# A change to a kernel

A Trainium2 kernel in raw Bass. Each change is traced through the code before it is run; then its result is given, and at the end why.

## The inputs

From the reference program:

~~~python
D_MODEL = 1024
BATCH = 1
SEQ = 1024
DEPTH = 2
DEC_BATCH = 8
DEC_SEQ = 16
PAST_LEN = 1024
CHUNK = 64
N_EVEN = (DEPTH + 1) // 2
N_ODD = DEPTH // 2
EPS = 1e-6
CONV_W = 4
NEG_INF = -1e30
LRU_WIDTH = D_MODEL // 2
LRU_HEADS = 8
LRU_BLOCK = LRU_WIDTH // LRU_HEADS
LRU_C = 8.0
HEAD_DIM = 64
ATT_HEADS = (D_MODEL // 2) // HEAD_DIM
ATT_KV_HEADS = 2
ATT_GROUP = ATT_HEADS // ATT_KV_HEADS
WINDOW = 128
ROT_DIM = HEAD_DIM // 4
ROPE_THETA = 500000.0
ATT_WIDTH = ATT_HEADS * HEAD_DIM
KV_WIDTH = ATT_KV_HEADS * HEAD_DIM
EVEN_IN = 2 * LRU_WIDTH + ATT_WIDTH + 2 * KV_WIDTH + ATT_WIDTH
EVEN_MIX = LRU_WIDTH + ATT_WIDTH
EVEN_SPLITS = (LRU_WIDTH, 2 * LRU_WIDTH, 2 * LRU_WIDTH + ATT_WIDTH,
               2 * LRU_WIDTH + ATT_WIDTH + KV_WIDTH, 2 * LRU_WIDTH + ATT_WIDTH + 2 * KV_WIDTH)
GDN_DK = 128
GDN_DV = 128
GDN_HEADS = D_MODEL // GDN_DV
GDN_KW = GDN_HEADS * GDN_DK
GDN_VW = GDN_HEADS * GDN_DV
GDN_CONV_CH = 2 * GDN_KW + GDN_VW
~~~

The reference program's inputs, by name, type and shape:

~~~text
x_prompt: float32 [1, 1024, 1024]
x_sample: float32 [8, 16, 1024]
state_lru_conv: float32 [1, 8, 3, 512]
state_lru_h: float32 [1, 8, 512]
cache_swa_k: float32 [1, 8, 128, 2, 64]
cache_swa_v: float32 [1, 8, 128, 2, 64]
state_gdn_conv: float32 [1, 8, 3, 3072]
state_gdn_s: float32 [1, 8, 8, 128, 128]
c_prompt: float32 [1, 1024]
c_sample: float32 [8, 1024]
ev_mod_w: float32 [1, 1024, 3072]
ev_mod_b: float32 [1, 3072]
ev_norm_pre: float32 [1, 1024]
ev_norm_post: float32 [1, 1024]
ev_w_in: float32 [1, 1024, 2304]
lru_conv_w: float32 [1, 4, 512]
lru_conv_b: float32 [1, 512]
lru_w_a: float32 [1, 8, 64, 64]
lru_b_a: float32 [1, 512]
lru_w_x: float32 [1, 8, 64, 64]
lru_b_x: float32 [1, 512]
lru_lambda: float32 [1, 512]
swa_sinks: float32 [1, 8]
ev_w_out: float32 [1, 1024, 1024]
od_mod_w: float32 [1, 1024, 3072]
od_mod_b: float32 [1, 3072]
od_norm_pre: float32 [1, 1024]
od_norm_post: float32 [1, 1024]
od_w_in: float32 [1, 1024, 4112]
gdn_conv_w: float32 [1, 4, 3072]
gdn_a_log: float32 [1, 8]
gdn_dt_bias: float32 [1, 8]
gdn_head_norm: float32 [1, 128]
od_w_out: float32 [1, 1024, 1024]
~~~

## The kernel

This version passes the check below. Parts that the changes do not touch are left out, as marked.

~~~python
from contextlib import ExitStack
import numpy as np
import concourse.bass as bass
from concourse import mybir
F32 = mybir.dt.float32
ALU = mybir.AluOpType
ACT = mybir.ActivationFunctionType
AX = mybir.AxisListType
P = 128
D = 1024
KT = D // P
SEQ, NS, DS = 1024, 8, 16
NT = SEQ // P + 1
TOK = NT * P
NC = TOK // 3
LW = 512
LM = LW // P
H = 8
HD = 64
TAPS = 4
PRE = TAPS - 1
UW = PRE + SEQ + NS * (PRE + DS)
UC = UW - PRE
US = PRE + SEQ
EPS = 1e-6
NEG = -1e30
WIN = 128
def wait(eng, sem, value):
    eng.wait_ge(sem, value)
    if not isinstance(value, int):
        eng.sem_inc(PASSED[eng.engine], 1)
PASSED = {}
BA_GROUPS = 4
GROUPS, GB = 12, 9
def _places():
    plan = []
    for batches, levels, steps, lo, hi, (start, level, step, end) in (
            (2, 6, 12, 0, 8 * GB, ([12, 4, 8], [6, 6, 0], 4, [8, 4])),
            (1, 3, 4, 8 * GB, 8 * GROUPS, ([4, 2, 4], [1, 1, 0], 1, [3, 1]))):
        weights = (start + (level * levels)[:3 * levels - (levels == 6)] + [step] * steps + end) * batches
        ends = [lo + (hi - lo) * sum(weights[:i + 1]) // sum(weights) for i in range(len(weights))]
        spans = list(zip([lo] + ends, ends))
        n = len(spans) // batches
        plan += [spans[i * n:(i + 1) * n] for i in range(batches)]
    return plan
PLACES = _places()
def ended(b, place):
    lo, hi = PLACES[b][place]
    return [g for g in range(GROUPS) if lo < 8 * g + 8 <= hi]
def ended_before(b, place, back):
    while place < back:
        if b == 0:
            return []
        b -= 1
        place += len(PLACES[b])
    return ended(b, place - back)
class Count:
    def __init__(self, eng, sem):
        self.eng, self.sem, self.n, self.base = eng, sem, 0, 0
        self.last = sem, 0
    def mark(self, ins):
        self.n += 1
        self.last = self.sem, self.base + self.n
        return ins.then_inc(self.sem, 1)
    def tell(self, ins, sem, value):
        self.last = sem, value
        return ins.then_inc(sem, 1)
    def sync(self):
        wait(self.eng, *self.last)
def tiles(eng, count, n, body):
    c0 = count.n if count else 0
    body(0)
    if count:
        per = count.n - c0
    with eng.Fori(1, n) as i:
        if count:
            count.base = (i - 1) * per
        body(i)
    if count:
        count.base = 0
        count.n = c0 + n * per
# ... lines 82 to 97 left out
def past(t, n):
    return not isinstance(t, int) or t >= n
def bc(ap, axis, n):
    a = ap.unsqueeze(axis)
    shape = list(a.shape)
    shape[axis] = n
    return a.broadcast_to(shape)
def encoder(nc, I, O):
    ctx = ExitStack()
    with ctx:
        sem_made = {}
        def sem(name):
            if name not in sem_made:
                sem_made[name] = ctx.enter_context(nc.semaphore(name))
            return sem_made[name]
        ARENA = 53100
        mem = ctx.enter_context(nc.sbuf_tensor("mem", [P, ARENA], F32))
        psum = ctx.enter_context(nc.psum_tensor("psum", [P, 8, 512], F32))
        at = [0]
        def take(*shape):
            n = int(np.prod(shape))
            ap = mem[:, at[0]:at[0] + n]
            at[0] += n
            assert at[0] <= ARENA, at[0]
            if len(shape) > 1:
                names = "abcd"[:len(shape)]
                ap = ap.rearrange(f"p ({' '.join(names)}) -> p {' '.join(names)}",
                                  **{k: s for k, s in zip(names[1:], shape[1:])})
            return ap
        HT = take(KT, TOK)
        YT = take(KT, TOK)
# ... lines 129 to 136 left out
        X = take(NT, D)
        x_end = at[0]
        def tok(ap, t):
            return ap[:, :, bass.ds(t * P, P)]
# ... lines 141 to 152 left out
        UA = take(LM, UW)
# ... lines 154 to 169 left out
        kc, vc = take(NS, P), take(NS, P)
        amask = take(2, 2 * WIN)
        smask = take(NS, 2 * WIN)
# ... lines 173 to 176 left out
        SS = take(8, 2 * WIN)
        PT = take(2, 4, P)
        qT = take(4, P)
        kT, V = take((NT + 1) * P), take(NT + 1, P)
        kw, vw = take(2 * P), take(2, P)
        mx, m2, nm, es, den, d2, rd = (take(8) for _ in range(7))
# ... lines 183 to 185 left out
        CV = take(3, UW)
        TH1 = take(UW)
        zt = take(2, NC)
        SQJ = take(P)
        HN = take(1)
# ... lines 191 to 198 left out
        KN, KNT, KD, VB = take(4, P), take(4, P), take(4, P), take(4, P)
        EA, EQ, UM, LV = take(4, P), take(4, P), take(4, P), take(2, 4, P)
        XI, YI, WI, OO, ON = take(4, P), take(4, P), take(4, P), take(4, P), take(4, P)
        RR, VN, QE, SP = take(P), take(P), take(P), take(P)
        SS1 = take(NS, P)
        VM = take(NS, P)
        KQ = take(2, P)
        KQS = take(2, P)
        hc_at = at[0]
        HC = take(5, NT)
        CA = take(5, NT, H)
        EG = take(H, 16)
        MU = take(2, 2, P)
        LM1 = take(7, P)
        CW = take(3 * H, TAPS)
# ... lines 214 to 225 left out
        XT = take(2, D)
        x1_dram = nc.dram_tensor("x1_dram", (P, NT, D), F32, kind="Internal").ap()
        row_dram = nc.dram_tensor("row_dram", (H, 2, TOK), F32, kind="Internal").ap()
        eg_dram = nc.dram_tensor("eg_dram", (H, 16), F32, kind="Internal").ap()
        block = ctx.enter_context(nc.Block())
        B = lambda b: psum[:, b, :]
        def knt(b, i):
            return KNT[:, i] if b < 2 else KQ[:, 0]
        @block.sync
        def _(sp):
# ... lines 236 to 238 left out
            def mod_rows(l):
                sp.dma_start(sel[0:9], I["sel"]).then_inc(sem("modb_in"), 16)
                sp.dma_start(modb[0:9], I["modb"][l:l + 1, :].broadcast_to([9, 3 * D])
                             ).then_inc(sem("modb_in"), 16)
                sp.dma_start(npost[0:9], I["npost"][l:l + 1, :].broadcast_to([9, D])
                             ).then_inc(sem("modb_in"), 16)
            def mod_loads(l, n):
                if n >= 2:
                    sp.wait_ge(sem("mod_mm"), 6 * l + n - 1)
                sp.dma_start(mw[:, n % 2], I["modw"][l, n]).then_inc(sem(f"mw_in{n % 2}"), 16)
# ... lines 249 to 265 left out
            def gate_loads(m):
                for q in range(2):
                    if isinstance(m, int) and m == 0:
                        sp.wait_ge(sem("xa_mm"), 3 * (3 + q))
                    else:
                        sp.wait_ge(sem("g_mm"), 6 * m + 3 * q - 3)
                    sp.dma_start(w0[:, q], I["w0"][bass.ds(m * 2 + (4 + q), 1)]
                                 .rearrange("a p k c -> p (a k) c")).then_inc(sem(f"w0_in{q}"), 16)
                if not (isinstance(m, int) and m == 0):
                    sp.wait_ge(sem("l_mm"), 6 * m)
                sp.dma_start(gw, I["gw"][bass.ds(m, 1)].rearrange("a p k c -> p (a k) c")
                             ).then_inc(sem("gw_in"), 16)
# ... lines 278 to 280 left out
            sp.wait_ge(sem("hist0"), 2 * LM)
            sp.dma_start(amask, I["amask"]).then_inc(sem("att_in"), 16)
            sp.dma_start(smask.rearrange("p s k -> p (s k)"),
                         I["smask"].broadcast_to([P, NS * 2 * WIN])).then_inc(sem("att_in"), 16)
            sp.dma_start(rope, I["rope"]).then_inc(sem("att_in"), 16)
            sp.dma_start(kc, I["kc"]).then_inc(sem("att_in"), 16)
            sp.dma_start(vc, I["vc"]).then_inc(sem("att_in"), 16)
            sp.dma_start(sinkP, I["sinkP"].broadcast_to([P, 8])).then_inc(sem("att_in"), 16)
# ... lines 289 to 314 left out
            def weights(h, m):
                sp.dma_start(wr[:, m], I["w1"][bass.ds(h * 4 + m, 1)]
                             .rearrange("a p k c -> p (a k) c")).then_inc(sem(f"w1_in{m}"), 16)
            def rows(h):
                sp.dma_start(rowb.rearrange("p a t -> p (a t)"),
                             row_dram[bass.ds(h, 1)].rearrange("a q t -> a (q t)")
                             .broadcast_to([P, 2 * TOK])).then_inc(sem("rowb_in"), 16)
# ... lines 322 to 380 left out
            def residual(t, slot, turn):
                if not (isinstance(turn, int) and turn == 0):
                    wait(sp, sem(f"y_out{slot}"), 16 * turn)
                sp.dma_start(XT[:, slot], x1_dram[:, bass.ds(t, 1)].rearrange("p a d -> p (a d)")
                             ).then_inc(sem(f"xt_in{slot}"), 16)
            def last(t, slot, turn):
                if not (isinstance(t, int) and t == NT - 1):
                    residual(t + 1, 1 - slot, turn + slot)
                wait(sp, sem("x1_done"), NT + t + 1)
                sp.dma_start(O["y"][:, bass.ds(t, 1)].rearrange("p a d -> p (a d)"), XT[:, slot]
                             ).then_inc(sem(f"y_out{slot}"), 16)
# ... lines 392 to 399 left out
        def _(pool):
# ... lines 401 to 404 left out
            def norm(l, t, slot):
                T = l * NT + t
                st = lambda q: stat[:, 3 * slot + q:3 * slot + q + 1]
                wait(pool, sem("n_ss"), T + 1)
                c.mark(pool.tensor_scalar(st(1), st(0), 1.0 / D, EPS, ALU.mult, ALU.add))
                c.sync()
                pool.tensor_tensor(st(2), st(1), halfneg[:, 0:1], ALU.pow).then_inc(sem("n_rs"), 1)
# ... lines 412 to 414 left out
            def hist(m):
                if isinstance(m, int):
                    wait(pool, sem("xa_ev"), 12)
                    wait(pool, sem("lru_in"), 16 * 8)
                pool.tensor_copy(cb0[:, bass.ds(m, 1), 0], UA[:, bass.ds(m, 1), SEQ:SEQ + PRE]
                                 ).then_inc(sem("hist0"), 1)
                s = UA[:, m, US:].rearrange("p (s u) -> p s u", s=NS)[:, :, DS:]
                pool.tensor_copy(cb0[:, m, 1:], s).then_inc(sem("hist0"), 1)
            for m in range(LM):
                hist(m)
            def stage(t):
                if not (isinstance(t, int) and t == 0):
                    wait(pool, sem("qkv_mm"), t)
                pool.tensor_copy(hst, tok(HT, t)).then_inc(sem("hst_ready"), 1)
            def window(t):
                stage(t + 1)
                wait(pool, sem("qT_ev"), t + 1)
                if not (isinstance(t, int) and t == 0):
                    wait(pool, sem("s_mm"), 4 * t)
                pool.tensor_copy(kw, kT[:, bass.ds(t * P, 2 * P)]).then_inc(sem("kw_ready"), 1)
                if not (isinstance(t, int) and t == 0):
                    wait(pool, sem("pv_mm"), 4 * t)
                pool.tensor_copy(vw, V[:, bass.ds(t, 2)]).then_inc(sem("vw_ready"), 1)
            wait(pool, sem("g_mm"), 6 * LM)
            stage(0)
            wait(pool, sem("l_y"), LM)
            wait(pool, sem("out0"), 32)
            c.mark(pool.memset(kT[:, 0:P], 0.0))
            c.mark(pool.memset(V[:, 0], 0.0))
            c.sync()
            tiles(pool, None, NT - 1, window)
            def stationary(l, t, slot, stage_to):
                if l or past(t, 2):
                    wait(pool, sem("out_mm"), l * NT + t - 1)
                pool.tensor_copy(stage_to[:, slot], tok(YT, t)).then_inc(sem("yst_ready"), 1)
            def out(l, t, slot, stage_to):
                if not (isinstance(t, int) and t == NT - 1):
                    stationary(l, t + 1, 1 - slot, stage_to)
                st = lambda q: stat[:, 6 + 5 * slot + q:7 + 5 * slot + q]
                wait(pool, sem("o_ss"), l * NT + t + 1)
                c.mark(pool.tensor_tensor(st(2), st(0), st(1), ALU.add))
                c.sync()
                c.mark(pool.tensor_scalar(st(3), st(2), 1.0 / D, EPS, ALU.mult, ALU.add))
                c.sync()
                pool.tensor_tensor(st(4), st(3), halfneg[:, 0:1], ALU.pow).then_inc(sem("o_rs"), 1)
# ... lines 460 to 469 left out
            def hist1(h):
                wait(pool, sem("pj_ev"), 9 * h + 9)
                wait(pool, sem("cs_in"), 48 * h + 48)
                for m in range(3):
                    pool.tensor_copy(CB1[:, bass.ds(h * 3 + m, 1), 0], U1[:, m:m + 1, SEQ:US]
                                     ).then_inc(sem("hist1"), 1)
                    pool.tensor_copy(
                        CB1[:, bass.ds(h * 3 + m, 1), 1:].rearrange("p a s u -> p (a s) u"),
                        U1[:, m, US:].rearrange("p (s u) -> p s u", s=NS)[:, :, DS:]
                    ).then_inc(sem("hist1"), 1)
            def delta(h, b):
                nb = 4 if b < 2 else 1
                T = 3 * h + b
# ... lines 483 to 493 left out
                for lv in range(7 if b < 2 else 4):
                    if lv == 0:
                        wait(pool, sem("e_exp"), T + 1)
                    elif lv == 2:
                        wait(pool, sem("um_ready"), T + 1)
                    if lv >= 2:
# ... lines 500 to 514 left out
                c.tell(pool.tensor_tensor(fo[:, 0:nb], f2[:, 0:nb], halfneg[:, 0:nb], ALU.pow),
                       sem("fo_ready"), T + 1)
            def head(h, ahead=True):
                for b in range(3):
                    delta(h, b)
                if ahead:
                    hist1(h + 1)
# ... lines 522 to 529 left out
        def _(pe):
            def mm(*a, **k):
                return pe.matmul(*a, **k)
            def tr(out, in_, n=P):
                return pe.transpose(out, in_, ident[0:n, 0:n])
            def mod_chunk(l, n, slot, turn):
                pe.wait_ge(sem(f"mw_in{slot}"), 16 * (3 * l + 1) + 16 * turn)
                if l or past(n, 2):
                    pe.wait_ge(sem("mod_ev"), 6 * l - 1 + n)
                for k in range(KT):
                    i = mm(B(4 + slot)[0:9], scT[:, k], mw[:, slot, k],
                           start=(k == 0), stop=(k == KT - 1))
                i.then_inc(sem("mod_mm"), 1)
            def mod_turn(l):
                pe.wait_ge(sem("mod_row"), l + 1)
                for j in range(16):
                    tr(B(6)[:, 9 * j:9 * j + 9], modrow[0:9, j * P:(j + 1) * P], 9)
                for w in range(2):
                    for n in range(2):
                        i = mm(B(2 * w + n), sel[0:9, w],
                               modrow[0:9, 2 * D + n * 512:2 * D + (n + 1) * 512],
                               start=True, stop=True)
                i.then_inc(sem("mod_tr"), 1)
            def norm(l, t, slot):
                pe.wait_ge(sem("n_xh"), l * NT + t + 1)
                if past(t, 2):
                    pe.wait_ge(sem("n_ev"), l * NT + t - 1)
                else:
                    pe.wait_ge(sem("mod_done"), l + 1)
                for k in range(KT):
                    i = tr(B(4 + 2 * slot + k // 4)[:, (k % 4) * P:(k % 4 + 1) * P],
                           xh[:, slot, k * P:(k + 1) * P])
                i.then_inc(sem("n_tp"), 1)
# ... lines 563 to 569 left out
            def project(c, slot, sname, wait):
                for n in range(3):
                    wait(n)
                    for k in range(KT):
                        i = mm(B(slot * 3 + n)[:, 0:NC], w0[:, slot, k], HT[:, k, n * NC:(n + 1) * NC],
                               start=(k == 0), stop=(k == KT - 1))
                    i.then_inc(sem(sname), 1)
# ... lines 577 to 580 left out
            def gates(m):
                first = isinstance(m, int) and m == 0
                for q in range(2):
                    pe.wait_ge(sem(f"w0_in{q}"), 16 * m + 48)
                    project(m, q, "g_mm",
                            lambda n: pe.wait_ge(sem("xa_ev"), 6 + 3 * q + n + 1) if first
                            else pe.wait_ge(sem("g_ev"), 6 * m + 3 * q + n - 5))
                pe.wait_ge(sem("gw_in"), 16 * m + 16)
                pe.wait_ge(sem("xc_ready"), m + 1)
                for i in range(6):
                    if not first or i >= 2:
                        pe.wait_ge(sem("lz_ev"), 6 * m + i - 1)
                    mm(B(6 + i % 2)[:, 0:NC], gw[:, i // 3], xc[:, (i % 3) * NC:(i % 3 + 1) * NC],
                       start=True, stop=True).then_inc(sem("l_mm"), 1)
            tiles(pe, None, LM, gates)
            pe.wait_ge(sem("g_ev"), 6 * LM)
            pe.wait_ge(sem("lz_ev"), 6 * LM)
            pe.wait_ge(sem("wqkv_in"), 16)
            def kv(t):
                pe.wait_ge(sem("hst_ready"), t + 1)
                if not (isinstance(t, int) and t == 0):
                    pe.wait_ge(sem("qkv_ev"), t)
                for k in range(KT):
                    mm(B(1)[:, 0:256], hst[:, k], wqkv[:, k, 512:], start=(k == 0), stop=(k == KT - 1))
            def queries(t):
                for k in range(KT):
                    i = mm(B(0), hst[:, k], wqkv[:, k, 0:512], start=(k == 0), stop=(k == KT - 1))
                i.then_inc(sem("qkv_mm"), 1)
            def att(t):
                first = isinstance(t, int) and t == 0
                sample = isinstance(t, int) and t == NT - 1
                pe.wait_ge(sem("rope_done"), t + 1)
                if not first:
                    pe.wait_ge(sem("qT_ev"), t)
                    pe.wait_ge(sem("o_ev"), t)
                for j in range(4):
                    tr(B(2)[:, j * P:(j + 1) * P], QK[:, 2 * j:2 * j + 2].rearrange("p v d -> p (v d)"))
                tr(B(3)[:, 0:P], QK[:, 8:10].rearrange("p v d -> p (v d)")).then_inc(sem("qk_tp"), 1)
                if not sample:
                    kv(t + 1)
                pe.wait_ge(sem("qT_ev"), t + 1)
                if not sample:
                    pe.wait_ge(sem("kw_ready"), t + 1)
                for u in range(4):
                    if not first or u >= 2:
                        pe.wait_ge(sem("s_add"), 4 * t + u - 1)
                    for a in range(2):
                        if sample:
                            s = 2 * u + a
                            for v in range(2):
                                vs = slice(v * HD, (v + 1) * HD)
                                q = qT.rearrange("p j t -> p (j t)")[vs, s * 64:(s + 1) * 64]
                                mm(B(4 + u % 2)[vs, a * 256:a * 256 + P], q, kc[vs, s],
                                   start=True, stop=True)
                                i = mm(B(4 + u % 2)[vs, a * 256 + P:a * 256 + 256], q,
                                       kT[vs, NT * P:(NT + 1) * P], start=True, stop=True)
                        else:
                            v, j = u // 2, 2 * (u % 2) + a
                            vs = slice(v * HD, (v + 1) * HD)
                            i = mm(B(4 + u % 2)[:, a * 256:(a + 1) * 256], qT[vs, j],
                                   kw[vs], start=True, stop=True)
                    i.then_inc(sem("s_mm"), 1)
                if not sample:
                    queries(t + 1)
                    pe.wait_ge(sem("vw_ready"), t + 1)
                def turn(u):
                    pe.wait_ge(sem("p_norm"), 4 * t + u + 1)
                    if not first or u >= 2:
                        pe.wait_ge(sem("pt_ev"), 4 * t + u - 1)
                    for a in range(2):
                        for w in range(2):
                            i = tr(B(6 + u % 2)[:, (2 * a + w) * P:(2 * a + w + 1) * P],
                                   SS[:, 2 * u + a, w * P:(w + 1) * P])
                    i.then_inc(sem("pt_tp"), 1)
                def weigh(u):
                    pe.wait_ge(sem("pt_ev"), 4 * t + u + 1)
                    for a in range(2):
                        if sample:
                            s = 2 * u + a
                            for v in range(2):
                                vs = slice(v * HD, (v + 1) * HD)
                                o = B(3)[vs, s * HD:(s + 1) * HD]
                                mm(o, vc[:, s, vs], PT[:, u % 2, 2 * a, vs], start=True, stop=False)
                                i = mm(o, V[:, NT, vs], PT[:, u % 2, 2 * a + 1, vs],
                                       start=False, stop=True)
                        else:
                            v, j = u // 2, 2 * (u % 2) + a
                            o = B(3)[v * HD:(v + 1) * HD, j * P:(j + 1) * P]
                            for w in range(2):
                                i = mm(o, vw[:, w, v * HD:(v + 1) * HD], PT[:, u % 2, 2 * a + w],
                                       start=(w == 0), stop=(w == 1))
                    i.then_inc(sem("pv_mm"), 1)
                turn(0)
                for u in range(1, 4):
                    turn(u)
                    weigh(u - 1)
                weigh(3)
            kv(0)
            queries(0)
            tiles(pe, None, 7, att)
            att(7)
            att(8)
            pe.wait_ge(sem("o_ev"), NT)
            pe.wait_ge(sem("wout_in"), 32)
            def out(l, t, slot, st, w):
                T = l * NT + t
                pe.wait_ge(sem("yst_ready"), T + 1)
                if past(T, 2):
                    pe.wait_ge(sem("out_ev"), T - 1)
                for n in range(2):
                    for k in range(KT):
                        i = mm(B(2 * slot + n), st[:, slot, k], w[:, k, n * 512:(n + 1) * 512],
                               start=(k == 0), stop=(k == KT - 1))
                i.then_inc(sem("out_mm"), 1)
            def out0(t, slot, turn):
                out(0, t, slot, yst, wout)
                if not (isinstance(t, int) and t in (0, 7, 8)):
                    mod_chunk(1, t - 1, 1 - slot, turn + slot - 1)
# ... lines 699 to 704 left out
            for n in range(3):
                for k in range(KT):
                    i = mm(B(5 + n)[0:40, 0:NC], wba[:, k], HT[:, k, n * NC:(n + 1) * NC],
                           start=(k == 0), stop=(k == KT - 1))
            i.then_inc(sem("ba_mm"), 1)
            def product(h, j):
                g, k = divmod(j, KT)
                m, n = divmod(g, 3)
                if k == 0:
                    if n == 0:
                        pe.wait_ge(sem(f"w1_in{m}"), 16 * h + 16)
                    if g < 2:
                        if not (isinstance(h, int) and h == 0):
                            pe.wait_ge(sem("z_ev"), 3 * h + g - 1)
                    elif g < 11:
                        pe.wait_ge(sem("pj_ev"), 9 * h + g - 1)
                    else:
                        pe.wait_ge(sem("z_ev"), 3 * h + 1)
                i = mm(B(g % 2)[:, 0:NC], wr[:, m, k], HT[:, k, n * NC:(n + 1) * NC],
                       start=(k == 0), stop=(k == KT - 1))
                if k == KT - 1:
                    i.then_inc(sem("pj_mm"), 1)
            def delta(h, b, ahead):
                first = isinstance(h, int) and h == 0 and b == 0
                nb = 4 if b < 2 else 1
                T = 3 * h + b
                col = lambda m, i: S1[:, m, (4 * b + i) * P:(4 * b + i + 1) * P]
                at_ = lambda bk, i: B(bk)[:, i * P:(i + 1) * P]
                place = iter(range(len(PLACES[b])))
                def between():
                    for j in range(*PLACES[b][next(place)]):
                        if ahead:
                            product(h + 1, j)
                pe.wait_ge(sem("s1_ready"), 3 * h + 3)
                if not first:
                    pe.wait_ge(sem("y1_done"), T)
                for m, bk, name in ((1, 2, "tk"), (0, 3, "tq"), (2, 4, "tv")):
                    for i in range(nb):
                        x = tr(at_(bk, i), col(m, i))
                    x.then_inc(sem(name), 1)
                between()
# ... lines 746 to 793 left out
                for i in range(nb):
                    c = 9 * h + 4 * b + i
                    if b < 2:
                        pe.wait_ge(sem("st_ready"), c + 1)
                        mm(at_(6, 0), knt(b, i), SP, start=True, stop=True).then_inc(sem("ks_mm"), 1)
                        if not (first and i == 0):
                            pe.wait_ge(sem("o_ready"), c)
                        mm(at_(7, 0), col(0, i), SP, start=True, stop=True).then_inc(sem("qs_mm"), 1)
                    else:
                        pe.wait_ge(sem("ss_in"), 16 * h + 16)
# ... lines 804 to 815 left out
                    pe.wait_ge(sem("r_ready"), c + 1)
                    mm(at_(6, 1), YI[:, i], RR, start=True, stop=True).then_inc(sem("tr_mm"), 1)
                    between()
                    pe.wait_ge(sem("vn_ready"), c + 1)
                    if b < 2:
                        mm(at_(6, 2), KD[:, i], VN, start=True, stop=True).then_inc(sem("kv_mm"), 1)
                    pe.wait_ge(sem("qe_ready"), c + 1)
                    mm(at_(7, 1), EQ[:, i], VN, start=True, stop=True).then_inc(sem("o_mm"), 1)
                    if b == 2:
                        pe.wait_ge(sem("vm_ready"), h + 1)
# ... lines 826 to 836 left out
                assert not list(place)
            def head(h, ahead=True):
                for b in range(3):
                    delta(h, b, ahead)
# ... lines 841 to 857 left out
        def _(act):
# ... lines 859 to 862 left out
            def square(l, t, slot):
                if l or past(t, 1):
                    wait(act, sem("n_ss"), l * NT + t)
                act.activation(oj, X[:, bass.ds(t, 1)].rearrange("p a d -> p (a d)"), ACT.Square,
                               accum_out=stat[:, 3 * slot:3 * slot + 1]).then_inc(sem("n_ss"), 1)
            def norm(l, t, slot):
                if not (isinstance(t, int) and t == NT - 1):
                    square(l, t + 1, 1 - slot)
                wait(act, sem("n_rs"), l * NT + t + 1)
                if l or past(t, 2):
                    wait(act, sem("n_tp"), l * NT + t - 1)
                act.activation(xh[:, slot], X[:, bass.ds(t, 1)].rearrange("p a d -> p (a d)"), ACT.Copy,
                               scale=stat[:, 3 * slot + 2:3 * slot + 3]).then_inc(sem("n_xh"), 1)
# ... lines 876 to 897 left out
            def lru(m):
                first = isinstance(m, int) and m == 0
                if first:
                    wait(act, sem("l_const"), 1)
                for g in range(6):
                    wait(act, sem("g_mm"), 6 * m + g + 1)
                    if not first or g >= 2:
                        wait(act, sem("g_ev"), 6 * m + g - 1)
                    act.activation(th[:, g % 2], B(g)[:, 0:NC], ACT.Tanh, scale=0.5
                                   ).then_inc(sem("g_th"), 1)
                for i in range(6):
                    wait(act, sem("l_mm"), 6 * m + i + 1)
                    if not first and i == 0:
                        wait(act, sem("l_y"), m)
                    dst = (tr, ti)[i // 3][:, (i % 3) * NC:(i % 3 + 1) * NC]
# ... lines 913 to 925 left out
                    wait(act, sem("qk_tp"), t)
                if isinstance(t, int) and t == 0:
                    wait(act, sem("l_y"), LM)
                    wait(act, sem("out0"), 32)
                if isinstance(t, int) and t == 8:
                    wait(act, sem("kout"), 16)
                c.mark(act.activation(QK[:, 0:8].rearrange("p (j v) d -> p v j d", v=2),
                                      B(0).rearrange("p (v j d) -> p v j d", v=2, j=4), ACT.Copy))
                c.mark(act.activation(QK[:, 8:10].rearrange("p v d -> p (v d)"), B(1)[:, 0:P], ACT.Copy))
                act.activation(V[:, bass.ds(t + 1, 1)].rearrange("p a d -> p (a d)"), B(1)[:, P:2 * P],
                               ACT.Copy).then_inc(sem("qkv_ev"), 1)
            def att(t):
                first = isinstance(t, int) and t == 0
                wait(act, sem("qk_tp"), t + 1)
                if not first:
                    wait(act, sem("s_mm"), 4 * t)
                if isinstance(t, int) and t == NT - 1:
                    c.mark(act.activation(
                        qT.rearrange("p j t -> p (j t)").rearrange("p (s j u) -> p j s u", s=NS, j=4),
                        B(2).rearrange("p (j s u) -> p j s u", s=NS, j=4), ACT.Copy))
                else:
                    c.mark(act.activation(qT.rearrange("p j t -> p (j t)"), B(2), ACT.Copy))
                act.activation(kT[:, bass.ds(t * P + P, P)], B(3)[:, 0:P], ACT.Copy
                               ).then_inc(sem("qT_ev"), 1)
                wait(act, sem("s_stat"), t + 1)
                for a in range(8):
                    c.mark(act.activation(SS[:, a], SS[:, a], ACT.Exp, scale=HD ** -0.5,
                                          bias=nm[:, a:a + 1], accum_out=den[:, a:a + 1]))
                act.activation(es, es, ACT.Exp).then_inc(sem("p_exp"), 1)
                if not (isinstance(t, int) and t == 8):
                    qkv_ev(t + 1)
                for u in range(4):
                    wait(act, sem("pt_tp"), 4 * t + u + 1)
                    if not first or u >= 2:
                        wait(act, sem("pv_mm"), 4 * t + u - 1)
                    act.activation(PT[:, u % 2].rearrange("p a t -> p (a t)"), B(6 + u % 2), ACT.Copy
                                   ).then_inc(sem("pt_ev"), 1)
            qkv_ev(0)
# ... lines 964 to 966 left out
            def out(l, t, slot, junk):
                T = l * NT + t
# ... lines 969 to 999 left out
            def leave(h, g):
                first = isinstance(h, int) and h == 0
                m, n = divmod(g, 3)
                bk = B(g % 2)
                wait(act, sem("pj_mm"), 12 * h + g + 1)
                if m == 3:
                    if not first or n >= 2:
                        wait(act, sem("z_ev"), 3 * h + n - 1)
                    act.activation(zt[:, n % 2], bk[:, 0:NC], ACT.Tanh, scale=0.5
                                   ).then_inc(sem("z_th"), 1)
                    return
                if not first and n == 0:
                    wait(act, sem("cv_done"), 3 * h)
                    wait(act, sem("hist1"), 6 * h)
                if n < 2:
                    i = act.activation(U1[:, m, PRE + n * NC:PRE + (n + 1) * NC], bk[:, 0:NC], ACT.Copy)
                else:
                    r = SEQ - 2 * NC
                    c.mark(act.activation(U1[:, m, PRE + 2 * NC:US], bk[:, 0:r], ACT.Copy))
                    i = act.activation(
                        U1[:, m, US:].rearrange("p (s u) -> p s u", s=NS)[:, :, PRE:],
                        bk[:, r:NC].rearrange("p (s u) -> p s u", s=NS), ACT.Copy)
                i.then_inc(sem("pj_ev"), 1)
            def silu_tanh(h, m):
                wait(act, sem("cv_done"), 3 * h + m + 1)
                if not (isinstance(h, int) and h == 0 and m == 0):
                    wait(act, sem("s1_ready"), 3 * h + m)
                act.activation(TH1[:, 0:UC], CV[:, m, 0:UC], ACT.Tanh, scale=0.5
                               ).then_inc(sem("th1"), 1)
            def delta(h, b, ahead):
                nb = 4 if b < 2 else 1
                T = 3 * h + b
                W0 = 15 * h + 6 * b
                place = iter(range(len(PLACES[b])))
                def between():
                    p = next(place)
                    if ahead:
                        for g in ended(b, p):
                            leave(h + 1, g)
                        if b == 2 and p in (3, 6, 9):
                            silu_tanh(h + 1, p // 3 - 1)
# ... lines 1041 to 1104 left out
                assert not list(place)
            def head(h, ahead=True):
                for b in range(3):
                    if b == 0:
                        if not (isinstance(h, int) and h == 0):
                            wait(act, sem("sso"), 3 * h)
                    else:
                        wait(act, sem("sso"), 3 * h + b)
                    delta(h, b, ahead)
# ... lines 1114 to 1129 left out
        def _(dve):
# ... lines 1131 to 1136 left out
            def mod_chunk(l, n, slot):
                dve.wait_ge(sem("mod_mm"), 6 * l + 1 + n)
                r = bass.ds(n * 512, 512)
                dve.tensor_tensor(modrow[0:9, r], B(4 + slot)[0:9], modb[0:9, r], ALU.add
                                  ).then_inc(sem("mod_ev"), 1)
# ... lines 1142 to 1180 left out
            dve.wait_ge(sem("sp_ln"), 1)
            c.mark(dve.tensor_scalar(ltmp[:, 3], lam, -1.0, 0.0, ALU.mult, ALU.max))
            c.mark(dve.tensor_scalar(gbias, gbias, 0.5, None, ALU.mult))
            c.sync()
# ... lines 1185 to 1189 left out
            def lru(m):
                first = isinstance(m, int) and m == 0
                one = bass.ds(m, 1)
                if first:
                    dve.wait_ge(sem("xa_ev"), 12)
                else:
# ... lines 1196 to 1228 left out
                for s in range(NS):
                    r = slice(SEQ + s * DS, SEQ + (s + 1) * DS)
                    c.mark(dve.tensor_tensor_scan(lh[:, r], la[:, r], lg[:, r], h0[:, one, s],
                                                  ALU.mult, ALU.add))
# ... lines 1233 to 1238 left out
                dve.scalar_tensor_tensor(y, lh, 0.5, y, ALU.mult, ALU.mult).then_inc(sem("l_y"), 1)
            tiles(dve, c, LM, lru)
            dve.wait_ge(sem("att_in"), 16 * 7)
            def rot(t):
                dve.wait_ge(sem("qkv_ev"), t + 1)
                cs = rope[:, bass.ds(t, 1), 0:16].rearrange("p a r -> p (a r)")
                sn = rope[:, bass.ds(t, 1), 16:32].rearrange("p a r -> p (a r)")
                c.mark(dve.tensor_tensor(ra, QK[:, :, 0:16], bc(cs, 1, 10), ALU.mult))
                c.mark(dve.tensor_tensor(rb[:, :, 0:8], QK[:, :, 8:16], bc(sn[:, 0:8], 1, 10), ALU.mult))
                c.mark(dve.tensor_tensor(rb[:, :, 8:16], QK[:, :, 0:8], bc(sn[:, 8:16], 1, 10), ALU.mult))
                c.sync()
                dve.tensor_tensor(QK[:, :, 0:16], ra, rb, ALU.add).then_inc(sem("rope_done"), 1)
            def att(t):
                first = isinstance(t, int) and t == 0
                sample = isinstance(t, int) and t == NT - 1
                for u in range(4):
                    dve.wait_ge(sem("s_mm"), 4 * t + u + 1)
                    if not first:
                        wait(dve, sem("pt_tp"), 4 * t + u - 3)
                    for a in range(2):
                        n = 2 * u + a
                        mask = smask[:, n] if sample else amask[:, 0 if first else 1]
                        i = dve.tensor_tensor_reduce(SS[:, n], B(4 + u % 2)[:, a * 256:(a + 1) * 256],
                                                     mask, 1.0, -3.0e38, ALU.add, ALU.max, mx[:, n:n + 1])
                        if a == 0:
                            c.mark(i)
                    i.then_inc(sem("s_add"), 1)
                sink = sinkS.broadcast_to([P, 8]) if sample else sinkP
                dve.wait_ge(sem("s_add"), 4 * t + 4)
                c.mark(dve.scalar_tensor_tensor(m2, mx, HD ** -0.5, sink, ALU.mult, ALU.max))
                c.sync()
                c.mark(dve.tensor_tensor(es, sink, m2, ALU.subtract))
                dve.tensor_scalar(nm, m2, -1.0, None, ALU.mult).then_inc(sem("s_stat"), 1)
                dve.wait_ge(sem("p_exp"), t + 1)
                c.mark(dve.tensor_tensor(d2, den, es, ALU.add))
                c.sync()
                c.mark(dve.reciprocal(rd, d2))
                c.sync()
                for u in range(4):
                    for a in range(2):
                        n = 2 * u + a
                        i = dve.tensor_scalar(SS[:, n], SS[:, n], rd[:, n:n + 1], None, ALU.mult)
                        if a == 0:
                            c.mark(i)
                    i.then_inc(sem("p_norm"), 1)
                if not sample:
                    rot(t + 1)
                dve.wait_ge(sem("pv_mm"), 4 * t + 4)
                if sample:
                    for j in range(4):
                        o = B(3).rearrange("p (s j u) -> p j s u", s=NS, j=4)[:, j]
                        y = YT[:, 4 + j, SEQ:].rearrange("p (s u) -> p s u", s=NS)
                        i = dve.scalar_tensor_tensor(y, o, 0.5, y, ALU.mult, ALU.mult)
                        if j < 3:
                            c.mark(i)
                    i.then_inc(sem("o_ev"), 1)
                else:
                    y = YT[:, 4:8, bass.ds(t * P, P)]
                    dve.scalar_tensor_tensor(y, B(3).rearrange("p (j u) -> p j u", j=4), 0.5, y,
                                             ALU.mult, ALU.mult).then_inc(sem("o_ev"), 1)
# ... lines 1299 to 1302 left out
            def out(l, t, slot, x, tmp):
                T = l * NT + t
# ... lines 1305 to 1315 left out
            def out0(t, slot, turn):
                out(0, t, slot, X[:, bass.ds(t, 1)].rearrange("p a d -> p (a d)"), otmp)
                if not (isinstance(t, int) and t in (0, 7, 8)):
                    mod_chunk(1, t - 1, 1 - slot)
# ... lines 1320 to 1324 left out
            dve.wait_ge(sem("ba_ln"), 1)
            c.mark(dve.scalar_tensor_tensor(Z2[0:H], Z[0:H], 0.0, Z1[0:H], ALU.max, ALU.add))
            c.sync()
            c.mark(dve.tensor_scalar(Z[0:H, 1], Z2[0:H, 1], nega[0:H], -1.0, ALU.mult, ALU.mult))
# ... lines 1329 to 1377 left out
            def gated(h, n):
                dve.wait_ge(sem("z_th"), 3 * h + n + 1)
                y = YT[:, bass.ds(h, 1), n * NC:(n + 1) * NC].rearrange("p a t -> p (a t)")
                dve.scalar_tensor_tensor(y, zt[:, n % 2], 1.0, B((9 + n) % 2)[:, 0:NC], ALU.add, ALU.mult
                                         ).then_inc(sem("z_ev"), 1)
            def silu(h, m):
                dve.wait_ge(sem("th1"), 3 * h + m + 1)
                if not (isinstance(h, int) and h == 0):
                    dve.wait_ge(sem("gq_mm"), 3 * h)
                    dve.wait_ge(sem("kq_ready"), h)
                c.mark(dve.scalar_tensor_tensor(S1[:, m, 0:SEQ], TH1[:, 0:SEQ], 1.0, CV[:, m, 0:SEQ],
                                                ALU.add, ALU.mult))
                sm = lambda a: a.rearrange("p (s u) -> p s u", s=NS)[:, :, 0:DS]
                c.tell(dve.scalar_tensor_tensor(S1[:, m, SEQ:].rearrange("p (s u) -> p s u", s=NS),
                                                sm(TH1[:, US:]), 1.0, sm(CV[:, m, US:]),
                                                ALU.add, ALU.mult), sem("s1_ready"), 3 * h + m + 1)
# ... lines 1394 to 1408 left out
            def delta(h, b, ahead):
                nb = 4 if b < 2 else 1
                T = 3 * h + b
# ... lines 1412 to 1527 left out
                assert not list(place)
            def head(h, ahead=True):
                for b in range(3):
                    delta(h, b, ahead)
# ... lines 1532 to 1542 left out
            def last(t, slot, turn):
                dve.wait_ge(sem(f"xt_in{slot}"), 16 * turn + 16)
                out(1, t, slot, XT[:, slot], otmp1)
            nine(dve, c, last)
def _rows(w):
    return np.ascontiguousarray(w.reshape(KT, P, -1).transpose(1, 0, 2))
def _cols(v):
    return np.ascontiguousarray(v.reshape(-1, P).T)
def _shape_constants():
# ... lines 1552 to 1567 left out
    pos = np.concatenate([np.arange(SEQ), np.tile(1024 + np.arange(DS), NS)]).astype(np.float32)
# ... lines 1569 to 1644 left out
_OUTS = {"y": (P, NT, D), "cb0": (P, LM, 1 + NS, PRE), "hc": (P, LM, 1 + NS), "kout": (2, P, 2, HD),
# ... lines 1646 to 1660 left out
def kernel(**inputs):
    import concourse.bacc as bacc
    from concourse.bass_utils import run_bass_kernel_spmd
    nc = bacc.Bacc("TRN2", target_bir_lowering=False, num_devices=1)
    arrays = {k: np.ascontiguousarray(v) for k, v in _lay_out(inputs).items()}
    ins = {k: nc.dram_tensor(k, v.shape, F32, kind="ExternalInput").ap() for k, v in arrays.items()}
    outs = {k: nc.dram_tensor(k, shape, F32, kind="ExternalOutput").ap() for k, shape in _OUTS.items()}
    encoder(nc, ins, outs)
    r = run_bass_kernel_spmd(nc, [arrays], core_ids=[0])
    return _read_out(r.results[0])
~~~

## The check

Each version is built for the chip and then run in the instruction-level simulator with its race detector on. The run must end, and the outputs must be finite and agree with the reference within bounds. A version can fail by a data race, a semaphore race, a deadlock, NaN or inf, wrong values, a read of memory that it has not written, or a refusal by the build. The simulator fills memory that was never written with NaN and refuses most reads of bytes that still belong to an earlier tile. The race detector takes semaphore waits and drains, with what follows from them, as order. Queue order serves between TensorE's matmuls and transposes, except in the row-tile case below; on another engine it does not order a compute instruction's write after an earlier compute instruction's read, whatever the distance. It also counts as data races, when nothing orders them, two engines on one PSUM bank and 32-partition quadrant, reads included; two matmuls from different row tiles of one tiling mode into one bank and quadrant; and two Pool instructions in which different Q7 cores both read or both write the same 16 partitions, the cores being counted from each operand's start partition. A wait on an engine's compute instruction covers its earlier compute instructions. Most reads of SBUF or PSUM bytes last written under another tensor's name are refused, padding included.

## Change 1, to the kernel above

~~~diff
--- before.py
+++ after.py
@@ -622,7 +622,9 @@
                 if not sample:
                     pe.wait_ge(sem("kw_ready"), t + 1)
                 for u in range(4):
-                    if not first or u >= 2:
+                    if sample and u == 0:
+                        pe.wait_ge(sem("s_add"), 4 * t)
+                    elif not first or u >= 2:
                         pe.wait_ge(sem("s_add"), 4 * t + u - 1)
                     for a in range(2):
                         if sample:
@@ -635,9 +637,8 @@
                                 i = mm(B(4 + u % 2)[vs, a * 256 + P:a * 256 + 256], q,
                                        kT[vs, NT * P:(NT + 1) * P], start=True, stop=True)
                         else:
-                            v, j = u // 2, 2 * (u % 2) + a
-                            vs = slice(v * HD, (v + 1) * HD)
-                            i = mm(B(4 + u % 2)[:, a * 256:(a + 1) * 256], qT[vs, j],
+                            vs = slice(a * HD, (a + 1) * HD)
+                            i = mm(B(4 + a)[:, (u % 2) * 256:(u % 2 + 1) * 256], qT[vs, u],
                                    kw[vs], start=True, stop=True)
                     i.then_inc(sem("s_mm"), 1)
                 if not sample:
@@ -648,14 +649,21 @@
                     if not first or u >= 2:
                         pe.wait_ge(sem("pt_ev"), 4 * t + u - 1)
                     for a in range(2):
+                        n = 2 * u + a if sample else 4 * a + u
                         for w in range(2):
                             i = tr(B(6 + u % 2)[:, (2 * a + w) * P:(2 * a + w + 1) * P],
-                                   SS[:, 2 * u + a, w * P:(w + 1) * P])
+                                   SS[:, n, w * P:(w + 1) * P])
                     i.then_inc(sem("pt_tp"), 1)
                 def weigh(u):
                     pe.wait_ge(sem("pt_ev"), 4 * t + u + 1)
-                    for a in range(2):
-                        if sample:
+                    if not sample:
+                        for w in range(2):
+                            for v in range(2):
+                                i = mm(B(3)[v * HD:(v + 1) * HD, u * P:(u + 1) * P],
+                                       vw[:, w, v * HD:(v + 1) * HD], PT[:, u % 2, 2 * v + w],
+                                       start=(w == 0), stop=(w == 1))
+                    else:
+                        for a in range(2):
                             s = 2 * u + a
                             for v in range(2):
                                 vs = slice(v * HD, (v + 1) * HD)
@@ -663,12 +671,6 @@
                                 mm(o, vc[:, s, vs], PT[:, u % 2, 2 * a, vs], start=True, stop=False)
                                 i = mm(o, V[:, NT, vs], PT[:, u % 2, 2 * a + 1, vs],
                                        start=False, stop=True)
-                        else:
-                            v, j = u // 2, 2 * (u % 2) + a
-                            o = B(3)[v * HD:(v + 1) * HD, j * P:(j + 1) * P]
-                            for w in range(2):
-                                i = mm(o, vw[:, w, v * HD:(v + 1) * HD], PT[:, u % 2, 2 * a + w],
-                                       start=(w == 0), stop=(w == 1))
                     i.then_inc(sem("pv_mm"), 1)
                 turn(0)
                 for u in range(1, 4):
@@ -1253,12 +1255,15 @@
                 sample = isinstance(t, int) and t == NT - 1
                 for u in range(4):
                     dve.wait_ge(sem("s_mm"), 4 * t + u + 1)
-                    if not first:
+                    if sample:
+                        wait(dve, sem("pt_tp"), 4 * t)
+                    elif not first:
                         wait(dve, sem("pt_tp"), 4 * t + u - 3)
                     for a in range(2):
-                        n = 2 * u + a
+                        n = 2 * u + a if sample else 4 * a + u
                         mask = smask[:, n] if sample else amask[:, 0 if first else 1]
-                        i = dve.tensor_tensor_reduce(SS[:, n], B(4 + u % 2)[:, a * 256:(a + 1) * 256],
+                        b, q = (u % 2, a) if sample else (a, u % 2)
+                        i = dve.tensor_tensor_reduce(SS[:, n], B(4 + b)[:, q * 256:(q + 1) * 256],
                                                      mask, 1.0, -3.0e38, ALU.add, ALU.max, mx[:, n:n + 1])
                         if a == 0:
                             c.mark(i)
@@ -1276,7 +1281,7 @@
                 c.sync()
                 for u in range(4):
                     for a in range(2):
-                        n = 2 * u + a
+                        n = 2 * u + a if sample else 4 * a + u
                         i = dve.tensor_scalar(SS[:, n], SS[:, n], rd[:, n:n + 1], None, ALU.mult)
                         if a == 0:
                             c.mark(i)
~~~

### Trace

1. The diff, hunk by hunk.
- Hunk 1 (PE `att`, score loop): for `sample and u == 0` the wait becomes `s_add >= 4*t`; the other trips keep `4*t + u - 1`.
- Hunk 2 (PE scores, prompt tiles): head half `vs` now follows `a`, query column is `qT[vs, u]`, output is `B(4 + a)[:, (u % 2)*256 : +256]`. Both banks 4 and 5 are written on every u.
- Hunk 3 (PE `turn`): the SS index is `4*a + u` for prompt tiles; banks 6/7 and PT slots unchanged.
- Hunks 4 and 5 (PE `weigh`): prompt tiles loop w outside, v inside, into `B(3)[v*64 : +64, u*128 : +128]`, reading `PT[:, u % 2, 2*v + w]`; the sample path is only re-indented.
- Hunk 6 (DVE `att`, reduce): the sample tile waits `pt_tp >= 4*t`; n is `4*a + u`; the read is `B(4 + a)` at columns `(u % 2)*256`.
- Hunk 7 (DVE normalise): n is `4*a + u` for prompt tiles.

2. Head numbering. Does slot n still hold the same head? Before: n = 2u + a, v = u // 2, j = 2(u % 2) + a, so n = 4v + j. After: v = a, j = u, n = 4a + u = 4v + j. Examples: u=0 gives n = 0, 4; u=1 gives 1, 5; u=3 gives 3, 7. All eight slots are written once, so `mx`, `nm`, `den`, `rd` and `sinkP` line up with the same heads. The values are consistent.

3. The two matmuls of one u. `qT[vs, u]` and `kw[vs]` start at partition 0 for a=0 and at 64 for a=1, so they belong to different row tiles. The Trainium skill, "PSUM — Partial Sum Buffer", states that different row tiles must not reach one bank at the same time. Here a=0 goes to bank 4 and a=1 to bank 5, and across all u bank 4 takes only row tile 0 and bank 5 only row tile 64. At the passage from t=7 to the sample tile, hunk 1 waits `s_add >= 32`, which follows `s_mm >= 32`, so the prompt matmuls are complete before the sample ones start. This closes.

4. Banks 4 and 5, PE against DVE. Producer: `pe.wait_ge(sem("s_add"), 4 * t + u - 1)` under `not first or u >= 2`, then matmuls into banks 4 and 5, `i.then_inc(sem("s_mm"), 1)`. Consumer: `dve.wait_ge(sem("s_mm"), 4 * t + u + 1)`, two `tensor_tensor_reduce` from `B(4 + b)`, `i.then_inc(sem("s_add"), 1)`. DVE step u of tile t brings `s_add` to 4t + u + 1.
- t=0, u=0: no wait; PE writes bank 4 columns 0:256 and bank 5 columns 0:256, all 128 partitions; `s_mm` = 1.
- t=0, u=1: `first` and u < 2, no wait; PE writes bank 4 columns 256:512 and bank 5 columns 256:512. DVE u=0 is released by `s_mm >= 1` and reads bank 4 columns 0:256 and bank 5 columns 0:256.
- t=0, u=2: PE waits `s_add >= 1`, which is DVE u=0 only; it writes columns 0:256 while DVE u=1, released by `s_mm >= 2`, reads columns 256:512 of the same banks.
- t=3, u=1: PE waits `s_add >= 12`, DVE u=3 of tile 2; DVE u=0 of tile 3 is again not covered.
- t=7, u=3: PE waits `s_add >= 30`, DVE u=1; DVE u=2 is not covered.

Question: does anything order PE step u+1 with DVE step u? DVE step u waits only for PE step u. PE step u+1 waits for DVE step u-1. In the old layout these two used opposite banks, `4 + u % 2`, and that alternation was what kept them apart. Now both touch banks 4 and 5 on all four quadrants. The same skill page states that a TensorE write and a VectorE read on one bank and quadrant collide even at disjoint columns, and the check counts that pair as a data race. No other wait stands between u=0 and u=1 in the PE loop, and DVE's `pt_tp` wait is skipped for `first`. The pair PE (t=0, u=1) and DVE (t=0, u=0) is unordered on banks 4 and 5, on every schedule.

5. The same banks across tiles. PE u=0 of tile t, for 1 ≤ t ≤ 7, waits `s_add >= 4t - 1`, DVE u=2 of tile t-1, not u=3. Earlier in PE order, `turn(0)` of tile t-1 waited `p_norm >= 4(t-1) + 1`, which DVE signals after `dve.wait_ge(sem("s_add"), 4 * t + 4)` of its own tile. That chain orders all reads of tile t-1 before tile t's writes, so this boundary is safe.

6. SS slots. DVE step u of tile t writes slots u and 4 + u after `pt_tp >= 4t + u - 3`, which is `turn(u)` of tile t-1; that turn reads slots u and 4 + u. For t=1, u=0: `pt_tp >= 1`, slots 0 and 4. It matches. The sample tile writes slots 2u and 2u + 1, read in tile 7 by various turns; `pt_tp >= 32` covers all four. `turn(u)` waits `p_norm >= 4t + u + 1`, and hunk 7 scales slots u and 4 + u in that step. ACT's Exp over all eight slots sits between `s_stat` and `p_exp`, unchanged. No fault in SS.

7. PT layout. `turn(u)` puts SS slot 4a + u, window half w, at block 2a + w of bank 6 + u % 2; ACT copies it to `PT[:, u % 2]`. `weigh(u)` reads block 2v + w with `vw[:, w, v*64 : +64]`, so a = v and the window half agree. The `pt_ev` and `pv_mm` counts remain four per tile.

8. Accumulation in bank 3. Order for one u: (w0, v0) start, (w0, v1) start, (w1, v0), (w1, v1). Two groups are open at once in one bank. v0 writes partitions 0:64 (quadrants 0, 1), v1 writes 64:128 (quadrants 2, 3). The Trainium skill, "PSUM — Partial Sum Buffer", states that a starting matmul clears the bits only on the quadrants it writes and that groups in different quadrants are independent. So the second start leaves v0's bits set and both sums add up. The groups at earlier u columns are finished before the next start clears the bank's bits, and data stays. All four matmuls contract over 128 partitions from partition 0, one row tile. The output position (v, j = u) equals the old `[v*HD, j*P]`, as the DVE `o_ev` read expects. `pv_mm` is on the last matmul in program order.

9. Semaphore totals and build. `s_add`, `pt_tp`, `s_mm` still get four increments per tile; the new targets 32 and 32 are reached by tile 7 without any dependence on tile 8's scores, reduces or turns, so no cycle arises. `b, q` and `n` depend on Python values only, also inside the `Fori` body. No memory is added and operand shapes are those used before. `qkv_ev` is partly left out and is not touched by the diff.

10. Weighing. Values, SS, PT and bank 3 hold up. The one fault is step 4: PE's score matmuls of step u+1 write banks 4 and 5 while DVE's reduces of step u read the other columns of those banks, with no wait between them. It is certain, and first met at tile 0 between PE u=1 and DVE u=0. The forecast is a PSUM bank conflict reported as a data race.

Verdict before the run: it fails with a data race (chance of passing: 4 in 100).

### Result

The version failed with a data race.

~~~text
PsumBankConflict: PSUM bank conflict (core 0): DVE READ(psum) and the earlier PE WRITE(psum) both use PSUM bank 4, partitions 0-31, and nothing orders them: the earlier instruction is PE instruction #484 and engine DVE is only synchronized with PE instructions through #483.
Prior Instruction I-1744 :  PE Matmult out=[dt.float32@psum_set+2304:[[4096, 128], [1, 256]]] in=[dt.float32@mem_set+49401:[[53100, 64], [1, 256]], dt.float32@mem_set+46457:[[53100, 64], [1, 128]]] start_tensor_calc=True stop_tensor_calc=True tile_size=(64, 128) tile_position=(0, 0) 
Current Instruction I-6494 : DVE TENSOR_TENSOR_REDUCE_ADD_MAX wait:S[s_mm]>=1 out=[dt.float32@mem_set+43257:[[53100, 128], [1, 256]], dt.float32@mem_set+49913:[[53100, 128], [1, 1]]] in=[dt.float32@psum_set+2048:[[4096, 128], [1, 256]], dt.float32@mem_set+39440:[[53100, 128], [1, 256]], -300000000000000000000000000000000000000, 1] isa_opcode=174 verify=True op_name=TENSOR_TENSOR_REDUCE_ADD_MAX rd1_en=True subdim=0 shape=CustomDveShape.TTSS imm2=0.0 row=1 perf_max=0 stateful=False 
~~~

## Trying a fix

Step 4 found this. PE #484 writes psum_set+2304, bank 4 columns 256:512 (u=1); DVE I-6494 reads psum_set+2048 after `s_mm>=1`, which reaches only #483. A repair must supply alternating bank pairs; banks 6 and 7 are idle during scores and keep both row tiles apart.

~~~diff
--- before.py
+++ after.py
@@ -639,5 +639,5 @@
                         else:
                             vs = slice(a * HD, (a + 1) * HD)
-                            i = mm(B(4 + a)[:, (u % 2) * 256:(u % 2 + 1) * 256], qT[vs, u],
+                            i = mm(B(4 + 2 * (u % 2) + a)[:, (u % 2) * 256:(u % 2 + 1) * 256], qT[vs, u],
                                    kw[vs], start=True, stop=True)
                     i.then_inc(sem("s_mm"), 1)
@@ -1263,5 +1263,5 @@
                         n = 2 * u + a if sample else 4 * a + u
                         mask = smask[:, n] if sample else amask[:, 0 if first else 1]
-                        b, q = (u % 2, a) if sample else (a, u % 2)
+                        b, q = (u % 2, a) if sample else (2 * (u % 2) + a, u % 2)
                         i = dve.tensor_tensor_reduce(SS[:, n], B(4 + b)[:, q * 256:(q + 1) * 256],
                                                      mask, 1.0, -3.0e38, ALU.add, ALU.max, mx[:, n:n + 1])
~~~

Neighbouring prompt steps now use banks 4/5 and 6/7, and reuse two steps later waits for `s_add`. The new risk is sharing 6/7 with the transposes. `weigh(3)` waited for every `pt_ev` of the tile before, and `turn(0)` waits for `p_norm`, which follows all reduces. At tile 0 the `lz_ev` wait frees them. No count changes. A fault hidden in the interleaved `weigh` groups remains possible but unlikely. Chance of passing: 88 in 100.

The patched version passed the check.

The run confirms, in the simulator only and not on a chip, that alternating bank pairs remove the conflict with both edits together; neither edit was tested alone. The patch cures the fault and adds no wait. The try says that a repair must supply alternating bank pairs; that is too strict, since a PE wait for `s_add >= 4 * t + u` before each step u other than the first of tile 0 would also order the pair, but would take away PE's step of lead (not run). Both row tiles stay in separate banks, and PE may still work one step ahead of DVE. Prompt scores now also occupy banks 6 and 7. The sample path already alternates banks and needs no mending.

## Why change 1 failed

Two engines on one bank and quadrant collide even at disjoint columns; the rule comes from the Trainium skill, "PSUM — Partial Sum Buffer". Before the change, `B(4 + u % 2)` put neighbouring steps in different banks, so a PE wait that lags two steps was enough.

By that page a chip is harmed too when the accesses overlap in time: a collision error and wrong reads (not run).

The trace in hindsight. Step 4 decided it and named the reported pair. Its counts recompute: `s_add` targets 1, 12 and 30 are DVE steps (0,0), (2,3) and (7,1).

One count is false: step 1 lists up to "Hunk 7", repeated as "hunk 7" in step 6; the diff has six hunks, the `turn` edit and the new `weigh` loop sharing the third.

The failing run stopped at the conflict and does not confirm them; the patched version keeps the SS, PT and bank 3 code of steps 6 to 8 and passed. No part of the verdict rested on left-out lines, and no second fault showed.

To carry over. When a change alters which PSUM bank a loop step writes, list the banks of neighbouring steps and check that the waits order the write against every other engine's access to that bank and quadrant. A wait that lags two steps is safe while neighbouring steps share no bank and quadrant, or while another wait orders them; separate columns of one bank do not replace that.
